# A change to a kernel

A Trainium2 kernel in Tile. Each change is traced through the code before it is run; then its result is given, and at the end why.

## The inputs

From the reference program:

~~~python
D_MODEL = 1024
BATCH = 1
SEQ = 256
DEPTH = 1
CHUNK = 64
N_META = 16
EPS = 1e-6
DN_HEADS = 8
DN_HEAD_DIM = 128
DN_QK = DN_HEADS * DN_HEAD_DIM
DN_V = DN_HEADS * DN_HEAD_DIM
CONV_WIDTH = 4
GLA_HEADS = 4
GLA_KEY_DIM = 128
GLA_VAL_DIM = 256
GLA_QK = GLA_HEADS * GLA_KEY_DIM
GLA_V = GLA_HEADS * GLA_VAL_DIM
GLA_RANK = 16
GLA_TAU = 16.0
N_GROUPS = 8
EXPERTS_PER_GROUP = 8
N_EXPERTS = N_GROUPS * EXPERTS_PER_GROUP
TOP_K = 2
D_EXPERT = 512
MOE_BLOCK = 256
IN_SPLITS = (DN_QK, DN_QK, DN_V, DN_V, DN_HEADS, DN_HEADS,
             GLA_QK, GLA_QK, GLA_V, GLA_V, GLA_RANK, D_MODEL, D_MODEL)
D_IN = sum(IN_SPLITS)
kernel_name = 'streaming_hybrid_deltanet_gla_hmoe'
_drawn_inputs = setup_inputs
def setup_inputs(seed: int = 0) -> dict:
    key = jax.random.key(seed)
    ks = jax.random.split(key, 24)
    def nrm(k, shape, scale):
        return jax.random.normal(k, shape, jnp.float32) * scale
    def gain(k, shape):
        return 1.0 + 0.05 * jax.random.normal(k, shape, jnp.float32)
    dt = jnp.exp(jax.random.uniform(ks[5], (DEPTH, DN_HEADS), jnp.float32,
                                    minval=float(np.log(1e-3)), maxval=float(np.log(1e-1))))
    return {
        'x': nrm(ks[0], (BATCH, SEQ, D_MODEL), 1.0),
        'meta_tokens': nrm(ks[1], (N_META, D_MODEL), 1.0),
        'norm_mix': gain(ks[2], (DEPTH, D_MODEL)),
        'w_in': nrm(ks[3], (DEPTH, D_MODEL, D_IN), D_MODEL ** -0.5),
        'conv_dn': nrm(ks[4], (DEPTH, CONV_WIDTH, DN_QK * 2 + DN_V), CONV_WIDTH ** -0.5),
        'a_log': jnp.log(jax.random.uniform(ks[6], (DEPTH, DN_HEADS), jnp.float32, minval=1.0, maxval=16.0)),
        'dt_bias': dt + jnp.log(-jnp.expm1(-dt)),
        'norm_head_dn': gain(ks[7], (DEPTH, DN_HEAD_DIM)),
        'w_proj_dn': nrm(ks[8], (DEPTH, DN_V, D_MODEL), DN_V ** -0.5),
        'w_alpha': nrm(ks[9], (DEPTH, GLA_RANK, GLA_QK), GLA_RANK ** -0.5),
        'b_alpha': nrm(ks[10], (DEPTH, GLA_QK), 0.1),
        'norm_head_gla': gain(ks[11], (DEPTH, GLA_VAL_DIM)),
        'w_proj_gla': nrm(ks[12], (DEPTH, GLA_V, D_MODEL), GLA_V ** -0.5),
        'w_out': nrm(ks[13], (DEPTH, D_MODEL, D_MODEL), D_MODEL ** -0.5),
        'norm_ffn': gain(ks[14], (DEPTH, D_MODEL)),
        'w_group': nrm(ks[15], (DEPTH, D_MODEL, N_GROUPS), D_MODEL ** -0.5),
        'b_group': nrm(ks[16], (DEPTH, N_GROUPS), 0.01),
        'w_router': nrm(ks[17], (DEPTH, D_MODEL, N_EXPERTS), D_MODEL ** -0.5),
        'b_router': nrm(ks[18], (DEPTH, N_EXPERTS), 0.01),
        'w1': nrm(ks[19], (DEPTH, N_EXPERTS, D_MODEL, D_EXPERT), D_MODEL ** -0.5),
        'w3': nrm(ks[20], (DEPTH, N_EXPERTS, D_MODEL, D_EXPERT), D_MODEL ** -0.5),
        'w2': nrm(ks[21], (DEPTH, N_EXPERTS, D_EXPERT, D_MODEL), D_EXPERT ** -0.5),
        'norm_final': gain(ks[22], (D_MODEL,)),
    }
def setup_inputs(seed=0):
    import zlib
    import numpy as np
    out = dict(_drawn_inputs(seed))
    spreads = {}
    factors = {'b_group': 5.026, 'b_router': 13.187, 'norm_head_gla': 2.69}
    for name, (base, spread) in spreads.items():
        noise = np.random.default_rng([zlib.crc32(name.encode()), seed]).standard_normal(out[name].shape)
        drawn = base * np.exp(spread * noise) if base else spread * noise
        out[name] = __import__('jax').numpy.asarray(drawn.astype(out[name].dtype))
    for name, factor in factors.items():
        out[name] = (out[name] * factor).astype(out[name].dtype)
    return out
~~~

## The kernel

This version passes the check below. Parts that the changes do not touch are left out, as marked.

~~~python
import math
from contextlib import ExitStack
import numpy as np
import concourse.bass as bass
import concourse.tile as tile
from concourse import mybir
from concourse.bass import ds
F32 = mybir.dt.float32
F32R = mybir.dt.float32r
BF16 = mybir.dt.bfloat16
I32 = mybir.dt.int32
AF = mybir.ActivationFunctionType
ALU = mybir.AluOpType
AX = mybir.AxisListType
PSUM = bass.MemoryType.PSUM
P = 128
D = 1024
KT = D // P
NX = 256
NM = 16
T = NX + NM
EPS = 1e-6
NEG = -30000.0
NE = 64
CAP = 32
ITEMS = 16
O_Q, O_K, O_V, O_Z, O_A, O_B = 0, 1024, 2048, 3072, 4096, 4104
# ... lines 28 to 32 left out
    def put(name, a):
        full = np.zeros((P, a.shape[1]), np.float32)
        full[:a.shape[0]] = a
        where[name] = (sum(c.shape[1] for c in cols), a.shape[1])
        cols.append(full)
# ... lines 38 to 47 left out
    put("negm", np.where((j // 32 == i // 32) & (j <= i) & (j % 32 < NM) & (i % 32 < NM), 0.0, NEG))
    put("blk8", (j // 8 == i // 8) * 1.0)
    put("mod8", (j % 8 == np.arange(8)[None, :]) * 1.0)
    put("blk8c", (j % 32 // 8 == np.arange(32)[None, :] // 8) * 1.0)
    for s in (8, 16, 32):
        put(f"lvl{s}", ((j // (2 * s) == i // (2 * s)) & (j % (2 * s) < s) & (i % (2 * s) >= s)) * 1.0)
    t = np.arange(32)[:, None]
    put("trirep", ((t <= i % 32) & (t < NM)) * 1.0)
    put("identrep", (t == i % 32) * 1.0)
    put("metaones", (t < NM) * np.ones((32, P)))
    put("metatri", ((t <= np.arange(32)[None, :]) & (t < NM)) * 1.0)
    put("diag", (j // 32 == np.arange(4)[None, :]) * 1.0)
    put("cmask", (j % 32 < NM) * 1.0)
    cuts.append(sum(c.shape[1] for c in cols))
    put("slots", np.broadcast_to(1.0 + np.arange(P) % CAP, (P, P)))
    put("wt8s", np.broadcast_to((8.0 - np.arange(8)) / 128, (P, 8)))
    put("wt8", np.broadcast_to(8.0 - np.arange(8), (P, 8)))
    put("steps", np.broadcast_to(32.0 * np.arange(1, 8), (P, 7)))
    put("icode", np.broadcast_to((np.arange(64)[:, None] * 8 + np.arange(1, 8)[None, :] + 1).reshape(1, 448), (P, 448)))
    put("ecode", np.broadcast_to(256.0 * np.arange(64), (P, 64)))
    return np.concatenate(cols, 1).astype(np.float32), where, cuts
CONSTS, CW, (CUT0, CUT1, CUT2) = const_array()
class Stop(Exception):
    pass
def build(tc, a, dbg=None, stop=None):
    nc = tc.nc
    V, S, G, PE = nc.vector, nc.scalar, nc.gpsimd, nc.tensor
    ctx = ExitStack()
    with ctx:
        _body(tc, a, dbg, stop, ctx, nc, V, S, G, PE)
def _body(tc, a, dbg, stop, ctx, nc, V, S, G, PE):
    def tap(name, ap):
        if dbg is not None and name in dbg:
            nc.sync.dma_start(dbg[name], ap)
    def stt(out, in0, scalar, in1, op0, op1, **kw):
        return V.scalar_tensor_tensor(out, in0, scalar, in1, op0=op0, op1=op1, **kw)
    def ts(out, in0, s1, s2, op0, op1=None, eng=None, **kw):
        e = eng or V
        if op1 is None:
            e.tensor_scalar(out, in0, s1, None, op0=op0, **kw)
        else:
            e.tensor_scalar(out, in0, s1, s2, op0=op0, op1=op1, **kw)
    def tt(out, in0, in1, op, eng=None):
        return (eng or V).tensor_tensor(out, in0, in1, op)
    def act(out, in_, func=AF.Copy, **kw):
        return S.activation(out, in_, func, **kw)
    def mm(out, lhsT, rhs, start=True, stop=True, **kw):
        return PE.matmul(out, lhsT, rhs, start=start, stop=stop, **kw)
    const = ctx.enter_context(tc.tile_pool(name="const", bufs=1))
    keep = ctx.enter_context(tc.tile_pool(name="keep", bufs=1))
    h = keep.tile([P, 2, D], F32, name="h")
    zero = keep.tile([P, P], BF16, name="zero")
    V.memset(zero, 0.0)
    xv = a["x"].rearrange("b (t p) d -> p (b t) d", p=P)
    late = ctx.enter_context(tc.tile_pool(name="late", bufs=1, reuse_waits="tile"))
    first = late.tile([P, 4 * D], F32, name="lateA")
    xm, xs = first[:NM, 0:D], first[:, D:4 * D].rearrange("p (i d) -> p i d", i=3)
    wsp = late.tile([P, KT, P], F32, name="lateB")
    c1 = const.tile([P, CUT1], F32, name="c1")
    nc.sync.dma_start(xm, a["meta_tokens"])
    nc.sync.dma_start(h[:, 0], xv[:, 0])
    nc.sync.dma_start(c1[:, 0:CUT0], a["consts"][:, 0:CUT0])
    nc.sync.dma_start(h[:, 1], xv[:, 1])
    ctile = [(c1, 0, CUT1)]
    def C(name, rows=P):
        o, n = CW[name]
        for t, lo, hi in ctile:
            if lo <= o < hi:
                return t[:rows, o - lo:o - lo + n]
    ident, ones = C("ident"), C("ones")
    def power(out, x, name):
        n, w = x.shape
        G.tensor_tensor(out, x, C(name, n)[:, :w], ALU.pow)
    w1v = a["w1"][0].rearrange("e (p k) f -> e p k f", p=P)
    w3v = a["w3"][0].rearrange("e (p k) f -> e p k f", p=P)
    w2v = a["w2"][0].rearrange("e (j p) d -> e p j d", p=P)
    nload, slab_dma, gathered, gather_after, lead = [0], [None], [None], [None], [None]
    def after(cell):
        return tc.issue_after(cell[0].ins) if cell[0] is not None else ExitStack()
    ring_free, ring = [], {}
    def ring_add(pool, *names):
        ring_free.extend((pool, n) for n in names)
    def ring_half(n):
        e, part, hf = n // 6, n // 2 % 3, n % 2
        if hf == 0:
            slot = ring_free.pop(0)
            ring[e, part] = (slot[0].tile([P, 4096], F32, name=slot[1], bufs=1), slot)
        t = ring[e, part][0]
        if part < 2:
            to, src = t.rearrange("p (w k f) -> p w k f", w=2, k=4)[:, hf], (w1v, w3v)[hf][e, :, 4 * part:4 * part + 4]
        elif e < NE - 1:
            to, src = t.rearrange("p (j d) -> p j d", j=4)[:, 2 * hf:2 * hf + 2], w2v[e, :, 2 * hf:2 * hf + 2]
        else:
            hs = slice(512 * hf, 512 * hf + 512)
            to, src = t.rearrange("p (j d) -> p j d", j=4)[:, :, hs], w2v[e, :, :, hs]
        with after(slab_dma):
            nc.sync.dma_start(to, src)
    def ring_more(n=6 * NE):
        while n and nload[0] < 6 * NE and (nload[0] % 2 or ring_free):
            ring_half(nload[0])
            nload[0] += 1
            n -= 1
    def ring_take(e, part):
        t, slot = ring.pop((e, part))
        ring_free.append(slot)
        return t
    mx = ExitStack()
    acts = mx.enter_context(tc.tile_pool(name="acts", bufs=1))
    lateC = late.tile([P, 4096], F32, name="lateC")
    lateD = late.tile([P, 4096], F32R, name="lateD")
    used = [0]
    def partC(n):
        used[0] += n
        assert used[0] <= 4096
        return lateC[:, used[0] - n:used[0]]
    cm = partC(CUT2 - CUT1)
    ctile.append((cm, CUT1, CUT2))
    small = acts.tile([P, 3 + 96 + 16 + 8], F32, name="small")
    nc.sync.dma_start(small, a["small"])
    convw = small[:, 3:99]
    tri = C("tri")
    wp = mx.enter_context(tc.tile_pool(name="wp", bufs=1))
    mr = ExitStack()
    xhl = mr.enter_context(tc.tile_pool(name="xhl", bufs=1, side="right"))
    wk = mr.enter_context(tc.tile_pool(name="wk", bufs=2, side="right"))
    pip = mx.enter_context(tc.tile_pool(name="pip", bufs=2, space=PSUM))
    pch = mx.enter_context(tc.tile_pool(name="pch", bufs=6, space=PSUM))
    warm = pip.tile([P, T], F32, name="ip")
    for _ in range(WARM):
        mm(warm[:, 0:P], zero, zero)
    def ps(n=0):
        return pch.tile([P, 512], F32, name=f"ch{n}", bufs=CH[n])
    def wt(shape, name, bufs=2, dt=F32):
        return wk.tile(shape, dt, name=name, bufs=bufs)
    slot_of = dict(kt="a", vr="b", dec="c", B="d", QK="e", Bs="f", Vv="g", Vt="i", x6="j", o="c", rr="f", qs="i", vt="j", vk="d",
                   mk4="a", mv4="b", mkm="c", mdd="e", mB="d", mvr="a", mvt="b", mj="y", lat="a",
                   gbs="a", gvt="b", gvm="c", gE="d", gkx="e", gkd="f", gkm="g", gS1="i", gS2="j", go="a", gj="y")
    def lane(n):
        def f(shape, name, bufs=None, dt=F32):
            if name in slot_of:
                return wk.tile(shape, dt, name=f"lane{n}{slot_of[name]}", bufs=1)
            return wk.tile(shape, dt, name=f"{name}_{n}", bufs=1)
        f.n = n
        f.ps = lambda: pch.tile([P, 512], F32, name=f"ch{n}", bufs=CH[n])
        return f
    def small_lane(n):
        def f(shape, name, bufs=None, dt=F32):
            if name in slot_of:
                i = "abcdefgijy".index(slot_of[name])
                t = glf[:, 4 + i // 2] if i < 8 else dnf[:, 6 + i // 2 % 2]
                t = t[:, i % 2 * P:i % 2 * P + P]
                return t[:, None, :] if len(shape) == 3 else t
            return wk.tile(shape, dt, name=f"{name}_{n}", bufs=1)
        f.n = n
        f.ps = lambda: pch.tile([P, 512], F32, name=f"ch{n}", bufs=CH[n])
        return f
    lanes = [lane(0), lane(1), small_lane(2)]
    slabs = []
    units = []
    def add_units(src, off, n, mov, names):
        for i in range(n):
            units.append(dict(name=names(i), slab=len(slabs), mov=mov))
            slabs.append((src, 0, KT, off + i * P, P))
    slab_tile, slab_done, s_out, ring_due = {}, [0], [1000], [0]
    def slab_load(s):
        while slab_done[0] <= s and slab_done[0] < len(slabs):
            i = slab_done[0]
            src, k0, kn, off, n = slabs[i]
            j = i % SLABS
            t = wp.tile([P, kn, n], F32, name=f"slab{j}")
            slab_dma[0] = nc.sync.dma_start(t, src.rearrange("(k p) c -> p k c", p=P)[:, k0:k0 + kn, off:off + n])
            slab_tile[i] = t
            slab_done[0] += 1
            ring_due[0] += PACE[i >= s_out[0]]
            while ring_due[0] >= 1:
                ring_more(1)
                ring_due[0] -= 1
    wsplit = {}
    def parts(key, k):
        j = key % 3
        if j == 2:
            return [wp.tile([P, k, 1024 // k], F32R, name=x) for x in ("wh", "wl")]
        return [lateD[:, o:o + 1024].rearrange("p (k c) -> p k c", k=k) for o in (2048 * j, 2048 * j + 1024)]
    def split(src_ap, n, key, eng):
        wh, wl = parts(key, KT)
        act(wh[:, :, :n], src_ap)
        tt(wl[:, :, :n], src_ap, wh[:, :, :n].bitcast(F32), ALU.subtract, eng=eng)
        wsplit[key] = (wh, wl)
    def prep(u):
        d = units[u]
        if "slab" not in d:
            split(wsp, P, u, V)
            return
        slab_load(d["slab"] + SLABS - 2)
        split(slab_tile[d["slab"]], P, u, V)
    xh = xhl.tile([P, KT, T], F32R, name="xh")
    xl = xhl.tile([P, KT, T], F32R, name="xl")
    w_in = a["w_in"][0]
    G.memset(wsp, 0.0)
    wiv = w_in.rearrange("(k p) c -> p k c", p=P)
    full = slice(0, T)
    xtok = slice(NM, T)
    def gla_units(kind, i):
        if kind == "q":
            add_units(w_in, O_GQ + i * 256, 2, xtok, lambda j: ("gq", 2 * i + j))
        elif kind == "k":
            add_units(w_in, O_GK + i * 256, 2, full, lambda j: ("gk", 2 * i + j))
        elif kind == "v":
            add_units(w_in, O_GV + i * 256, 2, full, lambda j: ("gv", i, j))
        else:
            add_units(w_in, O_R + i * 256, 2, xtok, lambda j: ("r", i, j))
    def dn_units(kind, i):
        off, mov = dict(k=(O_K, full), v=(O_V, full), q=(O_Q, slice(NM - 4, T)), z=(O_Z, xtok))[kind]
        add_units(w_in, off + i * 256, 2, mov, lambda j: (kind, 2 * i + j))
    for w in ORDER.split():
        if w == "s":
            units.append(dict(name=("s", 0), mov=full))
        elif w[0] == "g":
            gla_units(w[1], int(w[2]))
        else:
            dn_units(w[0], int(w[1]))
    add_units(w_in, O_G1, 8, xtok, lambda i: ("g1", i))
    add_units(w_in, O_G2, 8, xtok, lambda i: ("g2", i))
    add_units(a["w_proj_dn"][0], 0, 8, "dn", lambda i: ("y1", i))
    add_units(a["w_proj_gla"][0], 0, 8, "gla", lambda i: ("y2", i))
    slab_load(SLABS - 2)
    with nc.allow_non_contiguous_dma(reason="16 columns"):
        nc.sync.dma_start(wsp[:, :, 0:8], wiv[:, :, O_A:O_A + 8])
        nc.sync.dma_start(wsp[:, :, 32:40], wiv[:, :, O_B:O_B + 8])
        nc.sync.dma_start(wsp[:, :, 64:80], wiv[:, :, O_LR:O_LR + 16])
    nc.sync.dma_start(c1[:, CUT0:], a["consts"][:, CUT0:CUT1])
    nc.sync.dma_start(cm, a["consts"][:, CUT1:CUT2])
    dtb = acts.tile([P, 8], F32, name="dtb")
    nc.sync.dma_start(dtb, a["dt_bias"].to_broadcast([P, 8]))
    alb = acts.tile([P, 8], F32, name="alb")
    nc.sync.dma_start(alb, a["a_log"].to_broadcast([P, 8]))
    wal = acts.tile([P, 512], F32, name="wal")
    nc.sync.dma_start(wal[64:80], a["w_alpha"][0])
    nc.sync.dma_start(wal[80:81], a["b_alpha"])
    src = [(h[:, 0], P, NM), (h[:, 1], P, NM + P), (xm, NM, 0)]
    ssx, rsx = wt([P, 3], "ssx"), wt([P, 3], "rsx")
    V.memset(ssx, 1.0)
    act(rsx, ssx, AF.Square)
    for i in (2, 0, 1):
        x, n, col = src[i]
        ss, rs = ssx[:n, i:i + 1], rsx[:n, i:i + 1]
        if i == 0:
            stt(xs[:n, i], x, 1.0, x, ALU.mult, ALU.mult, accum_out=ss)
        else:
            act(xs[:n, i], x, AF.Square, accum_out=ss)
        ts(rs, ss, 1.0 / D, EPS, ALU.mult, ALU.add)
        power(rs, rs, "mhalf")
# ... lines 300 to 309 left out
    kqx = late.tile([P, 2, 4, 2, T], F32, name="lateA")
    dnx = late.tile([P, 8 * T + 16 * P], F32, name="lateB")
# ... lines 312 to 316 left out
    dnf = acts.tile([P, 8, NX], F32, name="dnf")
    glf = acts.tile([P, 8, NX], F32, name="glf")
    dn, gl, tg, mg = [], [], [], []
    def silu2(out, src_ap, n):
        th = wt([P, T], "th", bufs=2)
        act(th[:, :n], src_ap, AF.Tanh, scale=0.5)
        stt(out, th[:, :n], 1.0, src_ap, ALU.add, ALU.mult)
    def conv_evac(p, out, c, lo, end):
        n = end - lo
        w = convw[:, 4 * c:4 * c + 4]
        acc = wt([P, T], "acc", bufs=2)
        act(acc[:, :n], p[:, lo:end], AF.Copy, scale=w[:, 3:4])
        for back in (1, 2, 3):
            b = max(0, back - lo)
            stt(acc[:, b:n], p[:, lo + b - back:end - back], w[:, 3 - back:4 - back], acc[:, b:n], ALU.mult, ALU.add)
        silu2(out, acc[:, :n], n)
# ... lines 333 to 345 left out
            V.tensor_copy(lrT[64:80], p[64:80])
        elif kind == "v":
            hd = nm[1]
            conv_evac(p, vT[hd // 4][:, hd % 4, :], 16 + hd, 0, T)
        elif kind == "z":
            silu2(z2[nm[1]], p[:, :NX], NX)
        elif kind == "gq":
            t = gla_in["q", nm[1]] = wt([P, NX], "gq", bufs=2)
            act(t, p[:, :NX])
        elif kind == "gk":
            t = gla_in["k", nm[1]] = wt([P, T], "gk", bufs=2)
            act(t, p[:, :T])
        elif kind == "gv":
            t = gla_in["v", nm[1], nm[2]] = wt([P, T], "gv", bufs=4)
            act(t, p[:, :T])
        elif kind == "r":
            t = rT[nm[1], nm[2]] = wt([P, NX], "rT", bufs=4)
            silu2(t, p[:, :NX], NX)
        elif kind in ("g1", "g2"):
            act(tg[kind == "g2"][:, nm[1], :], p[:, :NX], AF.Tanh, scale=0.5)
        elif kind == "y1":
            stt(tg[0][:, nm[1], :], tg[0][:, nm[1], :], 1.0, p[:, :NX], ALU.add, ALU.mult)
        elif kind == "y2":
            m = tg[1][:, nm[1], :]
            stt(m, m, 1.0, p[:, :NX], ALU.add, ALU.mult)
            tt(tg[0][:, nm[1], :], tg[0][:, nm[1], :], m, ALU.add)
            act(mg[0][:, nm[1], :], tg[0][:, nm[1], :])
            tt(mg[1][:, nm[1], :], tg[0][:, nm[1], :], mg[0][:, nm[1], :].bitcast(F32), ALU.subtract)
    rtp = mo = ra = None
    def product(p, w, mv, k0, k1):
        wh, wl = w
        mh, ml = mv
        for k in range(k0, k1):
            mm(p, wh[:, k], mh(k), start=(k == 0), stop=False)
            mm(p, wh[:, k], ml(k), start=False, stop=False)
            behind[0] = mm(p, wl[:, k], mh(k), start=False, stop=(k == KT - 1))
    behind = [None]
    def moving(d):
        m = d["mov"]
        if m == "dn":
            return (lambda k: dn[0][:, k]), (lambda k: dn[1][:, k]), NX
        if m == "gla":
            return (lambda k: gl[0][:, k]), (lambda k: gl[1][:, k]), NX
        return (lambda k: xh[:, k, m]), (lambda k: xl[:, k, m]), m.stop - m.start
    def dense(u0, u1):
        for u in range(u0, u1):
            d = units[u]
            kind, hd = d["name"][:2]
            if d["name"] == ("g1", 0):
                yield [("pair", i) for i in range(4)]
                t = late.tile([P, 2, 8, NX], F32, name="lateA")
                tg.extend([t[:, 0], t[:, 1]])
                t = late.tile([P, 2, 8, NX], F32R, name="lateB")
                dn.extend([t[:, 0], t[:, 1]])
                background.append(halves(dn, dnf))
            if d["name"] == ("y1", 0):
                yield [("gla", i) for i in range(4)]
                nonlocal rtp, mo, ra
                drain_background()
                mr.close()
                rtp = ctx.enter_context(tc.tile_pool(name="rtp", bufs=1, side="right", reuse_waits="tile"))
                ra = ctx.enter_context(tc.tile_pool(name="ringa", bufs=1, side="right", reuse_waits="tile"))
                mo = ctx.enter_context(tc.tile_pool(name="mo", bufs=1, side="right", reuse_waits="tile"))
                c2 = mo.tile([P, CONSTS.shape[1] - CUT2], F32, name="c2")
                nc.sync.dma_start(c2, a["consts"][:, CUT2:])
                ctile.append((c2, CUT2, CONSTS.shape[1]))
                ring_add(ra, "ring0", "ring1")
                ring_add(late, "lateC")
                t = ra.tile([P, 2, 8, NX], F32R, name="ring2")
                gl.extend([t[:, 0], t[:, 1]])
                background.append(halves(gl, glf))
            if d["name"] == ("y2", 0):
                drain_background()
                ring_add(late, "lateB")
                for n in ("dnf", "glf"):
                    mg.append(acts.tile([P, 8, NX], F32R, name=n))
            if kind in ("gq", "gk", "gv", "r") and hd >= 2:
                yield [("gla", hd - 2)]
            if kind == "z" and hd >= 4:
                yield [("pair", (hd - 4) // 2)]
            mh, ml, n = moving(d)
            p = pip.tile([P, T], F32, name="ip")
            w = wsplit.pop(u)
            product(p[:, :n], w, (mh, ml), 0, 4)
            yield "half"
            if u + WB - 1 < len(units):
                prep(u + WB - 1)
            product(p[:, :n], w, (mh, ml), 4, 8)
            evac(d, p)
            yield d["name"]
    background = []
    def halves(out, x):
        for k in range(8):
            act(out[0][:, k], x[:, k])
            tt(out[1][:, k], x[:, k], out[0][:, k].bitcast(F32), ALU.subtract)
            yield
    def drain_background(n=None):
        while background and n != 0:
            if next(background[0], 0) == 0:
                background.pop(0)
            elif n:
                n -= 1
    abT = partC(T)
    lrT = abT
    G.memset(lrT[64:96], 1.0)
    for u in range(WB - 1):
        prep(u)
    ga = acts.tile([P, 3, 8], F32, name="ga")
    be = acts.tile([P, 3, 8], F32, name="be")
    gc = acts.tile([P, 2, 8], F32, name="gc")
    egc = acts.tile([P, 2, 8], F32, name="egc")
    negegc = acts.tile([P, 2, 8], F32, name="negegc")
    ekd = acts.tile([P, 2, 8], F32, name="ekd")
    egl = acts.tile([P, 2, 8], F32, name="egl")
    gmk = acts.tile([P, 3, 2], F32, name="gmk")
    ekm = acts.tile([P, 2], F32, name="ekm")
    la = partC(1024 + P + 24)
    def early(wt):
        ps = wt.ps
        p = ps()
        for c in range(2):
            PE.transpose(p[:, c * P:c * P + 64], abT[0:64, NM + c * P:NM + c * P + P], ident[0:64, 0:64])
        PE.transpose(p[:32, 2 * P:2 * P + 64], abT[0:64, 0:32], ident[0:64, 0:64])
        pl = []
        for c in range(3):
            q = ps()
            if c < 2:
                mm(q, lrT[64:81, NM + c * P:NM + c * P + P], wal[64:81])
            else:
                for hd in range(4):
                    mm(q[32 * hd:32 * hd + 32, 0:P], lrT[64:81, 0:32], wal[64:81, hd * P:hd * P + P])
            pl.append((q, 512 if c < 2 else P))
        pv = p[:, :3 * P].rearrange("p (c x) -> p c x", c=3)
        z = wt([P, 3, 8], "ez")
        bb = wt([P, 3, 8], "eb")
        V.memset(z[:, 2], 0.0)
        V.memset(bb[:, 2], 0.0)
        tt(z[:, 0:2], pv[:, 0:2, 0:8], dtb[:, None, :].to_broadcast([P, 2, 8]), ALU.add)
        tt(z[:32, 2], pv[:32, 2, 0:8], dtb[:32], ALU.add)
        V.tensor_copy(bb[:, 0:2], pv[:, 0:2, 32:40])
        V.tensor_copy(bb[:32, 2], pv[:32, 2, 32:40])
        az = la[:, 1024 + P:].rearrange("p (c x) -> p c x", c=3)
        act(az, z, AF.Abs)
        for c, (q, n) in enumerate(pl):
            act(la[:, c * 512:c * 512 + n], q[:, :n], AF.Abs)
        act(la, la, AF.Exp, scale=-1.0)
        ea = wt([P, 8], "ea")
        act(ea, alb, AF.Exp)
        act(be, bb, AF.Exp, scale=-1.0)
        act(la, la, AF.Ln, bias=1.0)
        stt(az, z, 0.0, az, ALU.max, ALU.add)
        stt(ga, az, -1.0, ea[:, None, :].to_broadcast([P, 3, 8]), ALU.mult, ALU.mult)
        ts(be, be, 1.0, None, ALU.add)
        V.reciprocal(be, be)
        for c, (q, n) in enumerate(pl):
            v = la[:, c * 512:c * 512 + n]
            stt(v, q[:, :n], 0.0, v, ALU.min, ALU.subtract)
        yield EW
        p = ps()
        gx = ga[:, 0:2, :].rearrange("p c x -> p (c x)")
        with tc.issue_after(behind[0].ins):
            mm(p[:, 0:16], tri, gx)
            mm(p[:, 16:32], ones, gx)
            mm(p[:, 32:40], C("trirep", 32), ga[:32, 2])
            mm(p[:, 40:48], C("metaones", 32), ga[:32, 2])
            mm(p[:, 48:56], C("identrep", 32), be[:32, 2])
        gcf, glf = gc.rearrange("p c x -> p (c x)"), wt([P, 16], "glf")
        V.tensor_copy(gcf, p[:, 0:16])
        V.tensor_copy(glf, p[:, 16:32])
        act(egc.rearrange("p c x -> p (c x)"), gcf, AF.Exp)
        act(egl.rearrange("p c x -> p (c x)"), glf, AF.Exp)
        tt(glf, glf, gcf, ALU.subtract)
        act(ekd.rearrange("p c x -> p (c x)"), glf, AF.Exp)
        ts(negegc, egc, -1.0, None, ALU.mult)
        mk = wt([P, 6, 4], "mk")
        tt(mk, p[:, 32:56].rearrange("p (a b) -> p a b", b=4), C("diag")[:, None, :].to_broadcast([P, 6, 4]), ALU.mult)
        V.tensor_reduce(gmk.rearrange("p a b -> p (a b)"), mk, axis=AX.X, op=ALU.add)
        tt(ekm, gmk[:, 1], gmk[:, 0], ALU.subtract)
        act(ekm, ekm, AF.Exp)
        ts(ekm, ekm, C("cmask"), None, ALU.mult)
        tap("gc", gc)
        tap("be", be)
        tap("la", la)
        yield 1
    blk8, blk8c, mod8, diag = C("blk8"), C("blk8c"), C("mod8"), C("diag")
    X32 = [partC(128).rearrange("p (n x) -> p n x", n=4) for i in range(2)]
    for x in X32:
        G.memset(x, 0.0)
    def inverse(B, n, top, wt):
        ps = wt.ps
        W = n * P
        def fl(t):
            return t.rearrange("p n x -> p (n x)")
        def masked(name, eng=G):
            t = wt([P, n, P], "Bs")
            tt(t, B, C(name)[:, None, :].to_broadcast([P, n, P]), ALU.mult, eng=eng)
            return t
        def narrow(name):
            return wt([P, n, 32], name)
        def block_product(x, y):
            p = ps()
            for m in range(n):
                for b in range(0, P, 32):
                    mm(p[b:b + 32, 32 * m:32 * m + 32], x[:, m, b:b + 32], y[:, m])
            return p[:, :32 * n]
        def widen(out, x, k):
            tt(out.rearrange("p n (b i) -> p n b i", i=32), x[:, :, None, :].to_broadcast([P, n, k, 32]),
               diag[:, None, :k, None].to_broadcast([P, n, k, 32]), ALU.mult)
        Vv = wt([P, n, P], "Vv")
        W, Vc, X = narrow("W"), narrow("Vc"), narrow("Xc")
        b8 = masked("blk8", BLK and G or V)
        bc, ex = wt([P, n, 8], "bc"), wt([P, n, 8, 8], "ex")
        V.tensor_reduce(bc, b8.rearrange("p n (b i) -> p n i b", i=8), axis=AX.X, op=ALU.add)
        tt(ex, bc[:, :, None, :].to_broadcast([P, n, 8, 8]), mod8[:, None, :, None].to_broadcast([P, n, 8, 8]), ALU.mult)
        yield 2
        p = ps()
        mm(p[:, :n * 64], blk8, ex.rearrange("p n k i -> p (n k i)"))
        lp = ex.rearrange("p n k i -> p (n k i)")
        act(lp, p[:, :n * 64])
        vc, tm = wt([P, n, 8], "vc"), wt([P, n, 8], "tm")
        G.tensor_copy(vc, mod8[:, None, :].to_broadcast([P, n, 8]))
        for k in range(7):
            tt(tm[:, :, k + 1:], ex[:, :, k, k + 1:], vc[:, :, k:k + 1].to_broadcast([P, n, 7 - k]), ALU.mult, eng=G)
            tt(vc[:, :, k + 1:], vc[:, :, k + 1:], tm[:, :, k + 1:], ALU.subtract, eng=G)
        tt(Vc.rearrange("p n (b i) -> p n b i", i=8), vc[:, :, None, :].to_broadcast([P, n, 4, 8]),
           blk8c.rearrange("p (b i) -> p b i", i=8)[:, None].to_broadcast([P, n, 4, 8]), ALU.mult)
        V.transpose(fl(W), fl(Vc))
        widen(Vv, Vc, 4)
        bs = masked("lvl8")
        yield 2
        for s in (8, 16):
            act(fl(X), block_product(bs, W))
            if top > s:
                bs = masked(f"lvl{2 * s}")
            yield 1
            tt(fl(W), fl(W), block_product(Vv, X), ALU.subtract)
            V.transpose(fl(Vc), fl(W))
            widen(Vv, Vc, 4)
            yield 1
            if top == s:
                inverse.out = Vv
                return
        x3, x6, Vt = X32[wt.n], wt([P, n, 64], "x6"), wt([P, n, 64], "Vt")
        G.memset(x6[0:64], 0.0)
        widen(Vt, W, 2)
        px = ps()
        for m in range(n):
            for b in (32, 96):
                mm(px[b:b + 32, 32 * m:32 * m + 32], bs[:, m, b:b + 32], W[:, m])
        for b in (32, 96):
            act(x3[b:b + 32], px[b:b + 32, 0:32 * n].rearrange("p (n x) -> p n x", n=n))
# ... lines 597 to 617 left out
    def meta(b, wt):
        ps = wt.ps
# ... lines 620 to 645 left out
        B = wt([P, 1, P], "mB")
# ... lines 647 to 661 left out
    def pair(hp, wt):
        ps = wt.ps
        h0 = 2 * hp
        b, i0 = h0 // 4, h0 % 4
        def K(hh, c):
            return kq[b][:, i0 + hh, 0, NM + c * P:NM + c * P + P]
        def Q(hh, c):
            return kq[b][:, i0 + hh, 1, NM + c * P:NM + c * P + P]
        def KQ(hh, c):
            return kq[b][:, i0 + hh, :, NM + c * P:NM + c * P + P]
        def VV(hh, c):
            return vT[b][:, i0 + hh, NM + c * P:NM + c * P + P]
        order = [(hh, c) for hh in range(2) for c in range(2)]
        def col(t, m):
            hh, c = order[m]
            return t[:, c, h0 + hh:h0 + hh + 1]
        def hc(t):
            return t[:, :, h0:h0 + 2].rearrange("p c x -> p x c")
# ... lines 680 to 722 left out
        B, QK = wt([P, 4, P], "B"), wt([P, 4, P], "QK")
# ... lines 724 to 785 left out
    half = acts.tile([P, 3], F32, name="half")
# ... lines 787 to 793 left out
    triu = acts.tile([P, P], I32, name="triu")
    V.tensor_copy(triu, tri)
    def gla(hd, wt):
        ps = wt.ps
# ... lines 798 to 820 left out
        E = wt([P, 1040], "gE")
# ... lines 822 to 888 left out
    nfp = const.tile([P, KT], F32, name="nfp")
    sob = const.tile([P, 2 * P], BF16, name="sob")
    V.tensor_copy(sob, c1[:, CUT0:])
    wr = acts.tile([P, KT, 72], F32, name="wr")
# ... lines 893 to 895 left out
    brt = const.tile([P, 72], F32, name="brt")
# ... lines 897 to 899 left out
    def router():
        for k in range(KT):
            ts(wr[:, k], wr[:, k], small[:, 99 + k:100 + k], None, ALU.mult)
            yield
    background.append(router())
    emitted = set()
    waiting = [(early, (), {("s", 0)}, ("early",))]
# ... lines 907 to 916 left out
    def step_chains():
        for i in range(3):
            if running[i] is None:
                for j, (f, args, needs, name) in enumerate(waiting):
                    if needs <= emitted and (name[0] == "meta") == (i == 2):
                        running[i] = [f(*args, lanes[i]), 0, name]
                        del waiting[j]
                        break
# ... lines 925 to 932 left out
    def drain(*names):
        while not set(names) <= emitted:
            tick[0] += 1
            step_chains()
# ... lines 937 to 952 left out
    hph = rtp.tile([P, 2, KT, P], F32R, name="hph")
    hpl = rtp.tile([P, 2, KT, P], F32R, name="hpl")
    ssp = rtp.tile([P, 2, 4], F32, name="ssp")
    lgp, hT = [ps(1), ps(1)], {}
    def logits(s):
        for k in range(2):
            for t in range(2):
                behind[0] = mm(lgp[t][:, 0:72], hT[s][:, k, t * P:t * P + P], wr[:, 2 * s + k], start=(s == 0 and k == 0), stop=(s == 3 and k == 1))
    for s in range(4):
        p = [pip.tile([P, T], F32, name="ip") for _ in range(2)]
# ... lines 963 to 977 left out
        for t in range(2):
# ... lines 979 to 982 left out
            junk = rtp.tile([P, 256], F32, name="junk")
# ... lines 984 to 987 left out
        hT[s] = rtp.tile([P, 2, NX], F32, name="hT", bufs=2)
# ... lines 989 to 996 left out
    rst = const.tile([P, 2], F32, name="rst")
# ... lines 998 to 1000 left out
    lg = const.tile([P, 2, 72], F32, name="lg")
    for t in range(2):
        stt(lg[:, t], lgp[t][:, 0:72], rst[:, t:t + 1], brt, ALU.mult, ALU.add)
    mx.close()
    ring_add(late, "lateD")
    tap("h", h)
    if stop == "mixer":
        return
    w2p = ctx.enter_context(tc.tile_pool(name="w2p", bufs=2, reuse_waits="tile"))
    pm = ctx.enter_context(tc.tile_pool(name="pm", bufs=1, space=PSUM, reuse_waits="tile"))
    C2 = C
    def rt(shape, name):
        return mo.tile(shape, F32, name=name)
    def rmax(out, x):
        V.tensor_reduce(out, x, axis=AX.X, op=ALU.max)
    b8, b88 = [P, 2, 8], [P, 8, 8]
    wt8, wt8s = C2("wt8"), C2("wt8s")
    def over_e(x):
        return x[:, :, None].to_broadcast(b88)
    def over_g(x):
        return x[:, None, :].to_broadcast(b88)
    def grid(x):
        return x.rearrange("p (g e) -> p g e", g=8)
# ... lines 1024 to 1036 left out
    oh12 = mo.tile([P, 2, 2, 64], BF16, name="oh12")
# ... lines 1038 to 1051 left out
    prk = pm.tile([P, 512], F32, name="misc")
    cold = pm.tile([P, 512], F32, name="h13")
# ... lines 1054 to 1056 left out
    def count(o, parts):
        parts = [(w, t, i) for w, t in parts for i in range(2)]
        for n, (w, t, i) in enumerate(parts):
            behind[0] = mm(o, w, oh12[:, t, i], start=(n == 0), stop=(n == len(parts) - 1))
# ... lines 1061 to 1089 left out
    cd1, cd2, niti = rt([P, 2], "cd1"), rt([P, 2], "cd2"), mo.tile([P, 1], I32, name="niti")
    items, itemi = rt([P, ITEMS], "items"), mo.tile([P, ITEMS], I32, name="itemi")
# ... lines 1092 to 1111 left out
    ring_add(ctx.enter_context(tc.tile_pool(name="ringb", bufs=1, reuse_waits="tile")), *(f"ring{i}" for i in range(3, 3 + RINGB)))
    ring_more()
    def bank(*names):
        return [pm.tile([P, 512], F32, name=n) for n in names]
    slots = C("slots")
    XG, WOT, SC = {}, {}, {}
    def gather(xg, ohs, n, kn=None, banks=("misc",)):
        kn = kn or min(KT, 512 // n)
        for i, k0 in enumerate(range(0, KT, kn)):
            p = pm.tile([P, 512], F32, name=banks[i % len(banks)])
# ... lines 1122 to 1130 left out
    def group(g):
        es = slice(GR * g, GR * g + GR)
        ohs = w2p.tile([P, 2, GR * CAP], F32R, name="ohs")
        orep = w2p.tile([P, 2, GR, P], F32, name="orep", bufs=1)
# ... lines 1135 to 1138 left out
        XG[g] = w2p.tile([P, KT, GR * CAP], F32, name="xg")
# ... lines 1140 to 1143 left out
        p = pm.tile([P, 512], F32, name="misc")
# ... lines 1145 to 1147 left out
        SC[g] = w2p.tile([P, GR, 2], F32, name="sc")
        V.tensor_copy(SC[g], p[:, 0:2 * GR].rearrange("p (e c) -> p e c", c=2))
        yield
        for e0 in range(0, GR, 2):
            p = pm.tile([P, 512], F32, name="misc")
# ... lines 1153 to 1155 left out
            WOT[g, e0] = w2p.tile([P, 2, 2, P], F32, name="wot", bufs=4)
            act(WOT[g, e0], p.rearrange("p (e t x) -> p e t x", e=2, t=2))
            yield
    def up(xg, pieces, cols, ph, between=None):
        for k in range(KT):
            if between and k == 4:
                between()
            w = pieces[k // 4].rearrange("p (w k f) -> p w k f", w=2, k=4)
            for j in range(4):
                lead[0] = mm(ph[32 * j:32 * j + 32, 0:256], xg[:, k, cols], w[:, :, k % 4, j * P:j * P + P],
                   start=(k == 0), stop=(k == KT - 1))
        return ph
    late_dve = [None]
    def swiglu(ph, sc):
        sl = w2p.tile([P, P], F32, name="sl")
        act(sl, ph[:, 0:P], AF.Silu, scale=sc[:, 0:1])
        hid = w2p.tile([P, P], F32, name="hid")
        late_dve[0] = V.scalar_tensor_tensor(hid, ph[:, P:256], sc[:, 0:1], sl, op0=ALU.mult, op1=ALU.mult)
        return hid
    def turn(hid):
        p = pm.tile([P, 512], F32, name="misc")
        PE.transpose(p[:, 0:P], hid, ident)
        hT = w2p.tile([P, P], F32, name="hT")
        V.tensor_copy(hT, p[:, 0:P])
        return hT
    def down_mm(py, hT, w, j):
        for hf in range(2):
            mm(py[hf][32 * j:32 * j + 32], hT[:, 32 * j:32 * j + 32], w[:, hf * 512:hf * 512 + 512])
    def scaled(py, sc):
        ys = w2p.tile([P, 1024], F32, name="ys")
        act(ys[:, 0:512], py[0], AF.Copy, scale=sc[:, 1:2])
        ts(ys[:, 512:1024], py[1], sc[:, 1:2], None, ALU.mult)
        return ys
    def down(hT, w2t, sc):
        py = bank("y0", "y1")
        w = w2t.rearrange("p (j d) -> p j d", j=4)
        for j in range(4):
            down_mm(py, hT, w[:, j], j)
        return scaled(py, sc)
    def back(out, wot, ys, start, stop):
        for t in range(2):
            for hf in range(2):
                mm(out[2 * t + hf], wot[:, t], ys[:, hf * 512:hf * 512 + 512], start=start, stop=stop)
    def overflow():
        n_over = nc.values_load(niti[0:1, 0:1], min_val=0, max_val=ITEMS - 1)
        with tc.If(n_over > 0):
            with tc.For_i(0, n_over) as it:
                ex = nc.values_load(itemi[0:1, ds(it, 1)], engines=(mybir.EngineType.SP,), min_val=0, max_val=NE - 1)
                dd = w2p.tile([P, 2, 2], F32, name="dd", bufs=1)
# ... lines 1205 to 1207 left out
                o1_, o2_ = (w2p.tile([P, 2, P], F32, name=n, bufs=1) for n in ("ov1", "ov2"))
                gt = w2p.tile([P, 2, 2], F32, name="ogt", bufs=1)
                ohs = w2p.tile([P, 2, GR * CAP], F32R, name="ohs")
                p, q = pm.tile([P, 512], F32, name="misc"), pm.tile([P, 512], F32, name="h13")
# ... lines 1212 to 1217 left out
                q = pm.tile([P, 512], F32, name="h13")
# ... lines 1219 to 1223 left out
                    V.tensor_copy(ohs[:, t, 0:CAP], o1_[:, t, 0:CAP])
                    PE.transpose(p[:, t * P:t * P + P], o1_[:, t], ident)
                wot = w2p.tile([P, 2, 2, P], F32, name="wot", bufs=4)
                V.tensor_copy(wot[:, 0], p[:, 0:256].rearrange("p (t x) -> p t x", t=2))
                xg = w2p.tile([P, KT, GR * CAP], F32, name="xg")
                for _ in gather(xg[:, :, 0:CAP], ohs[:, :, 0:CAP], CAP):
                    pass
                ph = pm.tile([P, 512], F32, name="h13")
                for k in range(KT):
                    wo = w2p.tile([P, 1024], F32, name="ys")
                    for w, src in enumerate((w1v, w3v)):
                        nc.sync.dma_start(wo[:, 512 * w:512 * w + 512], src[ds(ex, 1), :, k].rearrange("o p f -> (o p) f"))
                    for j in range(4):
                        lead[0] = mm(ph[32 * j:32 * j + 32, 0:256], xg[:, k, 0:CAP], wo.rearrange("p (w f) -> p w f", w=2)[:, :, j * P:j * P + P],
                           start=(k == 0), stop=(k == KT - 1))
                hT = turn(swiglu(ph, gt[:, 0]))
                py = bank("y0", "y1")
                for j in range(4):
                    wo = w2p.tile([P, 1024], F32, name="ys")
                    nc.sync.dma_start(wo, w2v[ds(ex, 1), :, j].rearrange("o p d -> (o p) d"))
                    down_mm(py, hT, wo, j)
                ys = scaled(py, gt[:, 0])
                for t in range(2):
                    py = bank("y0", "y1")
                    for hf in range(2):
                        hs = slice(512 * hf, 512 * hf + 512)
                        mm(py[hf], wot[:, 0, t], ys[:, hs])
                        tt(h[:, t, hs], h[:, t, hs], py[hf], ALU.add)
    nxt = group(0)
    next(nxt)
    next(nxt)
    def first_group():
        gather_after[0] = lead[0]
        next(nxt)
        next(nxt)
        gather_after[0] = None
        with after(gathered):
            gates()
        for _ in nxt:
            pass
    def keep_warm():
        dummy = pm.tile([P, 512], F32, name="misc")
        with after(lead):
            for _ in range(WARM4):
                mm(dummy[:, 0:P], zero, zero)
    last = None
    for e in range(NE):
        g, i = divmod(e, GR)
        if i == 0 and e:
            for _ in nxt:
                pass
            nxt = group(g + 1) if g + 1 < NE // GR else iter(())
        a0, a1 = ring_take(e, 0), ring_take(e, 1)
        with after(lead if e == 1 else [None]):
            ph = up(XG[g], (a0, a1), slice(CAP * i, CAP * i + CAP), bank("acc3" if e == 1 else "h13")[0],
                    {0: first_group, NE - 1: keep_warm}.get(e))
        hid = swiglu(ph, SC[g][:, i])
        if e == 0:
            nxt = group(1)
        if e == 1:
            acc = bank("acc0", "acc1", "acc2", "acc3")
        if last is not None:
            back(acc, *last, start=(e == 1), stop=False)
        hT = turn(hid)
        for _ in range(2):
            next(nxt, None)
        c0 = ring_take(e, 2)
        if e == NE - 1:
            break
        ys = down(hT, c0, SC[g][:, i])
        last = (WOT[g, i // 2 * 2][:, i % 2], ys)
        if e == 1:
            with tc.issue_after(late_dve[0].ins):
                overflow_list()
        if e == OVER:
            back(acc, *last, start=False, stop=False)
            last = None
            slab_dma[0] = None
            overflow()
            gathered[0] = None
        ring_more()
        if e == NE - 2:
            for t in range(2):
                for hf in range(2):
                    mm(acc[2 * t + hf], ident, h[:, t, hf * 512:hf * 512 + 512], start=False, stop=False)
            nfin = keep.tile([P, 2, D], F32, name="h")[:, 0]
            nc.sync.dma_start(nfin, a["norm_final"][None, :].to_broadcast([P, D]))
    py, sc, wot = bank("y0", "misc", "y1", "h13"), SC[g][:, i], WOT[g, i // 2 * 2][:, i % 2]
    ys = w2p.tile([P, 1024], F32, name="ys")
    w = c0.rearrange("p (j d) -> p j d", j=4)
    ss = [w2p.tile([P, 2], F32, name="fss") for _ in range(2)]
    o = [w2p.tile([P, D], F32, name="xg") for _ in range(2)]
    def home(t, hf):
        with after(lead):
            lead[0] = mm(acc[2 * t + hf], wot[:, t], ys[:, 512 * hf:512 * hf + 512], start=False, stop=True)
        act(o[t][:, 512 * hf:512 * hf + 512], acc[2 * t + hf], AF.Square, scale=D ** -0.5, accum_out=ss[t][:, hf:hf + 1])
    for hf in range(2):
        with after(lead):
            for q in range(2 * hf, 2 * hf + 2):
                for j in range(4):
                    lead[0] = mm(py[q][32 * j:32 * j + 32, 0:256], hT[:, 32 * j:32 * j + 32], w[:, j, 256 * q:256 * q + 256])
        q = 2 * hf
        act(ys[:, 256 * q:256 * q + 256], py[q][:, 0:256], AF.Copy, scale=sc[:, 1:2])
        ts(ys[:, 256 * q + 256:256 * q + 512], py[q + 1][:, 0:256], sc[:, 1:2], None, ALU.mult)
        if hf == 0:
            home(0, 0)
    for t, hf in ((1, 0), (0, 1), (1, 1)):
        home(t, hf)
    rs = []
    for t in range(2):
        rs.append(w2p.tile([P, 1], F32, name="rss"))
        with after(late_dve) if t else ExitStack():
            late_dve[0] = stt(rs[t], ss[t][:, 0:1], EPS, ss[t][:, 1:2], ALU.add, ALU.add)
        power(rs[t], rs[t], "mhalf")
        if t == 0:
            late_dve[0] = stt(o[0][:, 0:512], acc[0], rs[0], nfin[:, 0:512], ALU.mult, ALU.mult)
            nc.sync.dma_start(a["out"][0:P, 0:512], o[0][:, 0:512])
    for t, hf in ((0, 1), (1, 0), (1, 1)):
        hs = slice(512 * hf, 512 * hf + 512)
        with after(late_dve):
            stt(o[t][:, hs], acc[2 * t + hf], rs[t], nfin[:, hs], ALU.mult, ALU.mult)
        (nc.sync, S)[hf].dma_start(a["out"][t * P:t * P + P, hs], o[t][:, hs])
GR = 4
OVER = 7
WARM = 60
WARM2 = 80
WARM3 = 12
WARM4 = 50
SLABS = 5
BLK = 1
CH = (3, 2, 1)
EW = 5
TICKS = 1
WB = 3
PACE = (0.5, 0.75)
RINGB = 1
ORDER = "gq0 gk0 gv0 s gr0 k0 k1 v0 v1 q0 q1 k2 z0 k3 gv1 v2 z1 v3 gr1 q2 z2 q3 z3 gq1 gk1 gv2 gr2 gv3 gr3"
CHAINS = "m0 p0 g0 p1 g1 m1 p2 p3 g2 g3"
def layout(i):
    f = np.float32
    small = np.concatenate([
        i["norm_head_dn"][0].reshape(1, P).T, i["norm_head_gla"][0].reshape(2, P).T,
        i["conv_dn"][0].reshape(4, 24, P).transpose(2, 1, 0).reshape(P, 96),
        i["norm_ffn"][0].reshape(KT, P).T, i["norm_ffn"][0].reshape(P, KT),
        i["norm_mix"][0].reshape(KT, P).T], 1)
    out = {k: np.ascontiguousarray(v) for k, v in i.items() if k not in ("norm_head_dn", "norm_head_gla", "conv_dn", "norm_ffn", "norm_mix")}
    out["small"] = np.ascontiguousarray(small)
    out["consts"] = CONSTS
    return out
_SHAPE = (1, NX, D)
def kernel(**inputs):
    import concourse.bacc as bacc
    from concourse.bass_utils import run_bass_kernel_spmd
    arrays = layout({k: np.asarray(v) for k, v in inputs.items()})
    nc = bacc.Bacc("TRN2", target_bir_lowering=False, num_devices=1)
    a = {k: nc.dram_tensor(k, v.shape, mybir.dt.from_np(v.dtype), kind="ExternalInput").ap() for k, v in arrays.items()}
    a["out"] = nc.dram_tensor("out", (NX, D), F32, kind="ExternalOutput").ap()
    with tile.TileContext(nc) as tc:
        build(tc, a)
    r = run_bass_kernel_spmd(nc, [arrays], core_ids=[0])
    return r.results[0]["out"].reshape(_SHAPE)
~~~

## The check

Each version is built for the chip and then run in the instruction-level simulator with its race detector on. The run must end, and the outputs must be finite and agree with the reference within bounds. A version can fail by a data race, a semaphore race, a deadlock, NaN or inf, wrong values, a read of memory that it has not written, or a refusal by the build. The simulator fills memory that was never written with NaN and refuses most reads of bytes that still belong to an earlier tile. Tile gives a tile its slot at its first write; tiles of one tag take their slots in the order in which the code first writes them, while other ready work may be reordered; a deadlock over slots is found when the kernel is built.

## Change 1, to the kernel above

~~~diff
--- before.py
+++ after.py
@@ -170,8 +170,8 @@
     mr = ExitStack()
     xhl = mr.enter_context(tc.tile_pool(name="xhl", bufs=1, side="right"))
     wk = mr.enter_context(tc.tile_pool(name="wk", bufs=2, side="right"))
-    pip = mx.enter_context(tc.tile_pool(name="pip", bufs=2, space=PSUM))
-    pch = mx.enter_context(tc.tile_pool(name="pch", bufs=6, space=PSUM))
+    pip = mx.enter_context(tc.tile_pool(name="pip", bufs=3, space=PSUM))
+    pch = mx.enter_context(tc.tile_pool(name="pch", bufs=5, space=PSUM))
     warm = pip.tile([P, T], F32, name="ip")
     for _ in range(WARM):
         mm(warm[:, 0:P], zero, zero)
@@ -1351,7 +1351,7 @@
 WARM4 = 50
 SLABS = 5
 BLK = 1
-CH = (3, 2, 1)
+CH = (2, 2, 1)
 EW = 5
 TICKS = 1
 WB = 3
~~~

### Trace

1. The hunks, in order.
 - Hunk 1, `pip`: `bufs=2` becomes 3. This touches tag `ip` (`[P, T]` F32, T = 272), used by `warm`, by `dense` and by the output loop.
 - Hunk 1, `pch`: `bufs=6` becomes 5, the pool default.
 - Hunk 2: `CH = (3, 2, 1)` becomes `(2, 2, 1)`. Tag `ch0` loses one PSUM slot; `ch1` and `ch2` stay the same.

2. PSUM space. An `ip` tile is 272 * 4 = 1088 bytes, padded to one 2 KiB bank, so `pip` takes 3 banks. A chain tile `[P, 512]` F32 is exactly 2048 bytes, one bank. Every printed allocation in `pch` passes `bufs=CH[n]`, so the pool takes 2 + 2 + 1 = 5 banks. The total is 8, and the Trainium skill's page on PSUM gives 8 banks per partition. Space fits exactly, as 2 + 6 did before.

3. Third `ip` slot. `dense` makes `p = pip.tile(...)`, runs `product` and then `evac(d, p)`. Units 0, 1 and 2 can now sit in slots 0, 1 and 2, and unit 3 reuses the first slot after its evacuation. The first matmul of each has `start=(k == 0)`, and each tile owns a whole bank, so no start flag reaches a neighbour's bits. The output loop allocates two `ip` tiles per trip; three slots hold at least those two. This part only loosens an order.

4. Who uses `ch0`? `lanes = [lane(0), lane(1), small_lane(2)]`, and `f.ps` gives `name=f"ch{n}", bufs=CH[n]`. `step_chains` scans i = 0, 1, 2 and starts a chain under `(name[0] == "meta") == (i == 2)`. The entry `(early, (), {("s", 0)}, ("early",))` is first in `waiting` and is not named meta, so it runs on lane 0 or lane 1. The rest of `waiting` is left out, but either lane now has two slots.

5. How many chain banks does `early` need at once? First writes in code order:
 - `p = ps()`, written by the `PE.transpose` calls.
 - c = 0: `q = ps()`, written by `mm(q, lrT[64:81, ...], wal[64:81])`; call it q0.
 - c = 1: the same form, q1.
 - c = 2: q2, written by four matmuls into `q[32 * hd:32 * hd + 32, 0:P]`.
 Readers of p: the two `tt(z...)` adds and the two `V.tensor_copy(bb...)`. They depend on p, `dtb` and the memsets, and on no q.

6. Slots on paper with two. p takes slot 0 and q0 takes slot 1. q1 waits for p; does p ever free? Yes: its four readers run on VectorE without any q, so slot 0 goes to q1. q2 then needs q0 or q1 to be released.

7. When is q0 released? After its last reader. The readers are `act(la[:, c * 512:c * 512 + n], q[:, :n], AF.Abs)` and, further down, `stt(v, q[:, :n], 0.0, v, ALU.min, ALU.subtract)`. Between them stand `act(la, la, AF.Exp, scale=-1.0)` and `act(la, la, AF.Ln, bias=1.0)`, each over the whole of `la`, 1024 + 128 + 24 = 1176 columns. The last `stt` on q0 reads and writes `la[:, 0:512]`, so it follows Ln, which follows Exp.

8. What does Exp wait for? It reads columns 1024:1152, which the c = 2 pass writes with `act(la[:, 1024:1152], q2[:, :128], AF.Abs)`. That needs q2's matmuls, and q2's first write needs a slot. The same holds for q1: its `stt` also comes after Ln. The ring is q2 first write -> release of q0 or q1 -> their `stt` -> Ln -> Exp -> Abs of q2 -> q2 write.

9. Can reordering break the ring? Every edge is a data dependence or a slot release, so issuing other ready work earlier removes none. Another tag cannot lend a bank, since `ch0` and `ch1` have their own counts and the extra bank went to `ip`. With `CH[0]` at 3, the same trace gives p, q0, q1, and then q2 takes p's slot once p is read; q0, q1 and q2 are live together in exactly three slots. That is consistent with the passing version.

10. Other users of `ch0`: `pair`, `gla`, `meta` and parts of `inverse` are partly left out, so their peak is not judged. `block_product` results in `inverse` are consumed at once. `lgp = [ps(1), ps(1)]` uses `ch1`, which is unchanged.

11. Weighing. Space fits and the third `ip` slot is harmless. The ring in `early` is certain on every schedule and uses only printed lines: three q tiles must be live over two slots. Slot allocation at build time should find no way on, so the forecast is a deadlock reported by the build.

Verdict before the run: it deadlocks (chance of passing: 2 in 100).

### Result

The version deadlocked.

~~~text
DeadlockException: Deadlock detected!
Tile vc_2_2501 (needed by I-2503, InstTensorCopy from kernel.py::566) is waiting for a slot of tag 'vc_2' (without tag= or offset=, a tile's tag is its name) of pool 'wk' (bufs=1); all of that tag's slots are held by vc_2_1210.
Tile vc_1_2842 (needed by I-2844, InstTensorCopy from kernel.py::566) is waiting for a slot of tag 'vc_1' (without tag= or offset=, a tile's tag is its name) of pool 'wk' (bufs=1); all of that tag's slots are held by vc_1_1607.
Tile vc_0_3194 (needed by I-3196, InstTensorCopy from kernel.py::566) is waiting for a slot of tag 'vc_0' (without tag= or offset=, a tile's tag is its name) of pool 'wk' (bufs=1); all of that tag's slots are held by vc_0_1431.
Tile h_11118 (needed by I-11119, InstDMACopy from kernel.py::1310) is waiting for a slot of tag 'h' (without tag= or offset=, a tile's tag is its name) of pool 'keep' (bufs=1); all of that tag's slots are held by h_61.
Tile ch0_519 (needed by I-520, InstMatmult from kernel.py::95) is waiting for a slot of tag 'ch0' (without tag= or offset=, a tile's tag is its name) of pool 'pch' (bufs=2); all of that tag's slots are held by ch0_515, ch0_517.
Tile slab1_3333 (needed by I-3334, InstDMACopy from kernel.py::218) is waiting for a slot of tag 'slab1' (without tag= or offset=, a tile's tag is its name) of pool 'wp' (bufs=1); all of that tag's slots are held by slab1_2877.
Tile slab2_3423 (needed by I-3424, InstDMACopy from kernel.py::218) is waiting for a slot of tag 'slab2' (without tag= or offset=, a tile's tag is its name) of pool 'wp' (bufs=1); all of that tag's slots are held by slab2_3026.
Tile wh_3173 (needed by I-3175, InstActivation from kernel.py::93) is waiting for a slot of tag 'wh' (without tag= or offset=, a tile's tag is its name) of pool 'wp' (bufs=1); all of that tag's slots are held by wh_2879.
[cut]
~~~

## Trying a fix

Steps 6 to 8 found this fault: `ch0_519`, needed by `I-520`, is q2; `ch0_515` and `ch0_517` are q0 and q1, holding both slots. The cut message's other printed waits are likely consequences. q2 needs a bank outside `ch0`; lane 2's `ch2` should be idle before `meta`.

~~~diff
--- before.py
+++ after.py
@@ -469,5 +469,5 @@
         pl = []
         for c in range(3):
-            q = ps()
+            q = ps() if c < 2 else lanes[2].ps()
             if c < 2:
                 mm(q, lrT[64:81, NM + c * P:NM + c * P + P], wal[64:81])
~~~

q0 and q1 fit the two `ch0` slots once p is read, and q2 takes the single `ch2` slot, so Exp can run and release all three. Pool sizes stay 3 and 5 banks. `meta` likely follows `early`, so nothing should hold `ch2`. The remaining risk is a left-out chain or output line that needs three `ch0` tiles; lane 1 already serves chains with two, which makes passing likely. Chance of passing: 84 in 100.

The patched version passed the check.

The run confirms that q2 in `ch2` breaks the ring and that the left-out users of `ch0` get by with two slots; the patched version was not run on a chip. The patch cures the fault and keeps the 3 and 5 bank split and `CH = (2, 2, 1)`. It gives up lane 2's single bank until q2's `stt`. That `meta` follows `early` was a guess at left-out lines, as the try's "likely" says.

## Why change 1 failed

A tile's slot is free only after the tile's last use, so a tag needs as many slots as it has tiles that must be live together. The check states that a tile takes its slot at its first write, `bufs=CH[n]` sets the number of slots, and the message names the tiles that hold them. Before the change, `CH[0]` at 3 protected `early`: the third `q` took the slot that `p` left.

On a chip. The build stops while the instructions are being ordered, so no program exists and nothing reaches a chip.

The trace in hindsight. The forecast was right. Steps 5 to 8 decided it and hold, and the message shows the state that step 6 reached, with `p` no longer a holder. Step 4 left open whether `early` runs on lane 0 or lane 1; the tag `ch0` settles lane 0. Step 10 is wrong to list `meta` among the users of `ch0`: by the condition quoted in step 4 it runs only on lane 2, whose tiles have the tag `ch2`. Step 10 left the `ch0` peak of the partly printed chains unjudged; the patched version keeps `CH = (2, 2, 1)` and the 3 + 5 bank split and passes, so two slots suffice for them. The same pass settles step 3's harmless third `ip` slot for this check. No second fault showed.

To carry over. When a tag's slot count is cut, count the tiles of that tag that must be live at once, and include those held past an instruction over a shared buffer, like Exp and Ln over all of `la`, that itself waits for the tag's next tile.
